# A change to a kernel

A Trainium2 kernel in Tile. Each change is traced through the code before it is run; then its result is given, and at the end why.

## The inputs

From the reference program:

~~~python
D_MODEL = 1024
BATCH = 1
SEQ = 512
DEPTH = 2
CHUNK = 64
N_MEM = 256
D_MIX = D_MODEL
D_A = D_MIX // 2
D_B = D_MIX - D_A
HGRN_KDIM = 128
HGRN_HEADS = D_A // HGRN_KDIM
HGRN_VDIM = D_A // HGRN_HEADS
POOL_WINDOWS = (2, 4, 8, 16)
POOL_GROUPS = len(POOL_WINDOWS)
POOL_CH = D_B // POOL_GROUPS
D_IN = 4 * D_A + D_B
D_FF = ((8 * D_MODEL // 3) + 127) // 128 * 128
XA_HEADS = 4
XA_HEAD_DIM = D_MODEL // XA_HEADS
EPS = 1e-6
kernel_name = 'hymba_hgrn2_pool_macaron_memxattn'
_drawn_inputs = setup_inputs
def setup_inputs(seed: int = 0) -> dict:
    key = jax.random.key(seed)
    ks = jax.random.split(key, 24)
    f32 = jnp.float32
    def nrm(k, shape, scale):
        return jax.random.normal(k, shape, f32) * scale
    def gain(k, shape):
        return 1.0 + 0.1 * jax.random.normal(k, shape, f32)
    L, D, F = DEPTH, D_MODEL, D_FF
    return {
        'x': nrm(ks[0], (BATCH, SEQ, D), 1.0),
        'mem': nrm(ks[1], (BATCH, N_MEM, D), 1.0),
        'ffn1_norm': gain(ks[2], (L, D)),
        'ffn1_w1': nrm(ks[3], (L, D, F), D ** -0.5),
        'ffn1_w3': nrm(ks[4], (L, D, F), D ** -0.5),
        'ffn1_w2': nrm(ks[5], (L, F, D), F ** -0.5),
        'mix_norm': gain(ks[6], (L, D)),
        'w_in': nrm(ks[7], (L, D, D_IN), D ** -0.5),
        'lb_logits': nrm(ks[8], (L, D_A), 1.0),
        'hgrn_norm': gain(ks[9], (L, D_A)),
        'pool_w': nrm(ks[10], (L, POOL_GROUPS, POOL_CH, POOL_CH), POOL_CH ** -0.5),
        'pool_scale': gain(ks[11], (L, D_B)),
        'w_out': nrm(ks[12], (L, D_MIX, D), D_MIX ** -0.5),
        'xa_norm': gain(ks[13], (L, D)),
        'mem_norm': gain(ks[14], (L, D)),
        'xa_wq': nrm(ks[15], (L, D, D), D ** -0.5),
        'xa_wkv': nrm(ks[16], (L, D, 2 * D), D ** -0.5),
        'xa_wo': nrm(ks[17], (L, D, D), D ** -0.5),
        'ffn2_norm': gain(ks[18], (L, D)),
        'ffn2_w1': nrm(ks[19], (L, D, F), D ** -0.5),
        'ffn2_w3': nrm(ks[20], (L, D, F), D ** -0.5),
        'ffn2_w2': nrm(ks[21], (L, F, D), F ** -0.5),
        'final_norm': gain(ks[22], (D,)),
    }
def setup_inputs(seed=0):
    import zlib
    import numpy as np
    out = dict(_drawn_inputs(seed))
    spreads = {}
    factors = {'xa_norm': 4.622, 'mem_norm': 3.164}
    for name, (base, spread) in spreads.items():
        noise = np.random.default_rng([zlib.crc32(name.encode()), seed]).standard_normal(out[name].shape)
        drawn = base * np.exp(spread * noise) if base else spread * noise
        out[name] = __import__('jax').numpy.asarray(drawn.astype(out[name].dtype))
    for name, factor in factors.items():
        out[name] = (out[name] * factor).astype(out[name].dtype)
    return out
~~~

## The kernel

This version passes the check below. Parts that the changes do not touch are left out, as marked.

~~~python
from contextlib import ExitStack
import concourse.bass as bass
import concourse.tile as tile
from concourse import mybir
from concourse.masks import make_identity
from concourse._compat import with_exitstack
F32 = mybir.dt.float32
F32R = mybir.dt.float32r
I32 = mybir.dt.int32
AF = mybir.ActivationFunctionType
ALU = mybir.AluOpType
AX = mybir.AxisListType
P = 128
D = 1024
T = 512
M = 256
L = 2
NK = D // P
NT = T // P
DA = 512
H = 4
FF = 2816
NJ = FF // P
# ... lines 24 to 30 stand in the diff
    nc = tc.nc
    pe, act, dve, pool = nc.tensor, nc.scalar, nc.vector, nc.gpsimd
    const = ctx.enter_context(tc.tile_pool(name="const", bufs=1))
    wp = ctx.enter_context(tc.tile_pool(name="wp", bufs=3))
    hp = ctx.enter_context(tc.tile_pool(name="hp", bufs=16))
    sp = ctx.enter_context(tc.tile_pool(name="sp", bufs=19))
    tp = ctx.enter_context(tc.tile_pool(name="tp", bufs=2))
    sm = ctx.enter_context(tc.tile_pool(name="sm", bufs=3))
    pacc = ctx.enter_context(tc.tile_pool(name="pacc", bufs=4, space=bass.MemoryType.PSUM))
    pp = ctx.enter_context(tc.tile_pool(name="pp", bufs=4, space=bass.MemoryType.PSUM))
    def acc_tile():
# ... lines 42 to 149 stand in the diff
        mss = sm.tile([P, 2], F32, tag="mss", name="mss", bufs=1)
        for i in range(2):
            t = s_tile([P, D], F32, "mraw")
            nc.scalar.dma_start(t, ap["mem"][0, i * P:(i + 1) * P, :])
            junk = s_tile([P, D], F32, "mjunk")
            act.activation(junk, t, AF.Square, accum_out=mss[:, i:i + 1])
            mr.append(t)
        mrs = sm.tile([P, 2], F32, tag="mrs", name="mrs", bufs=1)
        dve.tensor_scalar(mss, mss, 1.0 / D, EPS, op0=ALU.mult, op1=ALU.add)
# ... lines 159 to 164 stand in the diff
                for i in range(2):
# ... lines 166 to 182 stand in the diff
                self.sq = s
            else:
# ... lines 185 to 220 stand in the diff
                for c, e in todo:
                    a = (whl[0][:, e, c * P:(c + 1) * P], whl[1][:, e, c * P:(c + 1) * P])
                    mm3(accs[c], a, parts[g[e]], start=gi == 0 and e == 0, stop=last and e == n - 1)
# ... lines 224 to 279 stand in the diff
        def levels():
            tot = f
            for m in (1, 2, 4, 8, 16, 32, 64, 128, 256):
                nb = T // (2 * m)
                tots = [None, None]
                for g in range(2):
                    if m == 1:
                        for hh in range(2):
                            ps = ps_tile()
                            for i in range(NT):
                                sl = slice(i * P, (i + 1) * P)
                                pe.matmul(ps[:, sl], kg[g][:, hh, sl], q[g][:, hh, sl], start=True, stop=True)
                            dve.tensor_tensor(atd[g][:, hh], ps.rearrange("p (i t) -> p i t", t=P),
                                              ident.rearrange("p (o t) -> p o t", o=1).broadcast_to([P, NT, P]), op=ALU.mult)
                            yield
                    if m <= 32:
                        ps = ps_tile()
                        for hh in range(2):
                            for i in range(NT):
                                sl = slice(i * P, (i + 1) * P)
                                rhs = qf[g][:, hh, sl].rearrange("p (b e j) -> p b e j", e=2, j=m)[:, :, 1, :]
                                o = ps[:, (hh * NT + i) * 64:(hh * NT + i + 1) * 64]
                                pe.matmul(o, kg[g][:, hh, sl], rhs, start=True, stop=True)
                        for hh in range(2):
                            o = atd[g][:, hh].rearrange("p i (b e j) -> p i b e j", e=2, j=m)
                            src = ps[:, hh * 256:(hh + 1) * 256].rearrange("p (i b j) -> p i b j", i=NT, j=m)
# ... lines 306 to 312 stand in the diff
                            for i in range(NT):
                                a = kg[g][:, hh, i * P:i * P + 64]
                                b = qf[g][:, hh, i * P + 64:(i + 1) * P]
# ... lines 316 to 322 stand in the diff
                            off[2 * g + hh] = s_tile([P, 768], F32, "off")
                            for e in range(2):
                                a = kg[g][:, hh, 2 * e * P:(2 * e + 1) * P]
                                b = qf[g][:, hh, (2 * e + 1) * P:(2 * e + 2) * P]
                                pe.matmul(ps[:, (hh * 2 + e) * P:(hh * 2 + e + 1) * P], a, b, start=True, stop=True)
# ... lines 328 to 334 stand in the diff
                            for e in range(2):
# ... lines 336 to 342 stand in the diff
                        qv = qf[g].rearrange("p h (b e j) -> p h b e j", e=2, j=m)
                        for hh in range(2):
                            dve.tensor_tensor(kv[:, hh, :, 0, :], kv[:, hh, :, 0, :],
                                              tv[:, hh, :, 1:2].broadcast_to([P, nb, m]), op=ALU.mult)
                            dve.tensor_tensor(qv[:, hh, :, 1, :], qv[:, hh, :, 1, :],
                                              tv[:, hh, :, 0:1].broadcast_to([P, nb, m]), op=ALU.mult)
# ... lines 349 to 354 stand in the diff
            for _ in range(n):
                next(lev, None)
        step(2)
# ... lines 358 to 364 stand in the diff
            act.activation(t3, t1, AF.Sigmoid)
            pool.tensor_tensor(sg[h // 2][:, h % 2], t1, t3, op=ALU.mult)
# ... lines 367 to 375 stand in the diff
                    sl = slice(i * P, (i + 1) * P)
                    mm3(accs[i], (norm.h[k][0][:, sl], norm.h[k][1][:, sl]), (wh[:, e], wl[:, e]),
                        start=k == 0, stop=k == NK - 1)
            step(2)
# ... lines 380 to 389 stand in the diff
            for t in (u, sa, sb):
                pool.memset(t[:, :16], 0.0)
            dve.tensor_tensor(u[:, 16:], ps, r, op=ALU.mult)
            src, dst, w_ = u, sa, 1
            while w_ < win:
# ... lines 395 to 415 stand in the diff
            col = [0, 384, 640]
            for i in range(NT):
                if i < 3:
# ... lines 419 to 448 stand in the diff
            t = s_tile([P, 2, 2, M], F32R, "mn")
            for e in range(2):
                k = 2 * k2 + e
                split(t[:, 0, e], t[:, 1, e], memT[:, k], scale=vcol("mem_norm", l, k))
                mn.append((t[:, 0, e], t[:, 1, e]))
# ... lines 454 to 468 stand in the diff
        sr = sm.tile([P, NT], F32, tag="sr", name="sr", bufs=2)
        dve.tensor_scalar(sr, norm.col, XSCALE, None, op0=ALU.mult)
        pr = []
        for i in range(NT):
            sl = slice(i * P, (i + 1) * P)
            pi = s_tile([P, XH, M], F32, "p")
            mx = sm.tile([P, XH], F32, tag="mx", name="mx")
            su = sm.tile([P, XH], F32, tag="su", name="su")
            for hp_ in range(2):
                ps = ps_tile()
                for hh in range(2):
                    h = 2 * hp_ + hh
                    for c in range(2):
                        x = qT[2 * h + c]
                        mm3(ps[:, hh * M:(hh + 1) * M], (x[0][:, sl], x[1][:, sl]), kT[2 * h + c], start=c == 0, stop=c == 1)
                dve.reduce_max(mx[:, 2 * hp_:2 * hp_ + 2], ps.rearrange("p (h m) -> p h m", m=M), axis=AX.X)
                nb_ = mx[:, 2 * hp_:2 * hp_ + 2]
                dve.tensor_scalar(nb_, nb_, sr[:, i:i + 1], -1.0, op0=ALU.mult, op1=ALU.mult)
                for hh in range(2):
                    h = 2 * hp_ + hh
                    act.activation(pi[:, h], ps[:, hh * M:(hh + 1) * M], AF.Exp, bias=mx[:, h:h + 1], scale=sr[:, i:i + 1],
                                   accum_out=su[:, h:h + 1])
            dve.reciprocal(su, su)
            for h in range(XH):
                dve.tensor_scalar(pi[:, h], pi[:, h], su[:, h:h + 1], None, op0=ALU.mult)
            pr.append(pi)
# ... lines 495 to 557 stand in the diff
_OUTS = [((1, 512, 1024), 'float32')]
def kernel(**inputs):
    import numpy as _np
    import concourse.bacc as _bacc
    import concourse.tile as _tile
    from concourse import mybir as _mybir
    from concourse.bass_utils import run_bass_kernel_spmd as _run
    nc = _bacc.Bacc("TRN2", target_bir_lowering=False, num_devices=1)
    arrays, args = {}, {}
    for name in _INS:
        a = _np.ascontiguousarray(inputs[name])
        arrays[f"in_{name}_dram"] = a
        args[name] = nc.dram_tensor(f"in_{name}_dram", a.shape, _mybir.dt.from_np(a.dtype), kind="ExternalInput").ap()
    outs = []
    for i, (shape, dtype) in enumerate(_OUTS):
        dt = _mybir.dt.from_np(_np.dtype(dtype))
        outs.append(nc.dram_tensor(f"out_{i}_dram", shape, dt, kind="ExternalOutput").ap())
# ... lines 575 to 578 left out
~~~

## The check

Each version is built for the chip and then run in the instruction-level simulator with its race detector on. The run must end, and the outputs must be finite and agree with the reference within bounds. A version can fail by a data race, a semaphore race, a deadlock, NaN or inf, wrong values, a read of memory that it has not written, or a refusal by the build. The simulator fills memory that was never written with NaN and refuses most reads of bytes that still belong to an earlier tile. Tile gives a tile its slot at its first write; tiles of one tag take their slots in the order in which the code first writes them, while other ready work may be reordered; a deadlock over slots is found when the kernel is built.

## Change 1, to the kernel above

~~~diff
--- before.py
+++ after.py
@@ -24,7 +24,7 @@
 EPS = 1e-6
 XH = 4
 XSCALE = 256.0 ** -0.5
-VECS = [("ffn1_norm", 8), ("mix_norm", 8), ("xa_norm", 8), ("mem_norm", 8), ("ffn2_norm", 8),
+VECS = [("mix_norm", 8), ("xa_norm", 8), ("mem_norm", 8), ("ffn2_norm", 8),
         ("hgrn_norm", 4), ("pool_scale", 4), ("lb_logits", 4)]
 @with_exitstack
 def trunk_kernel(ctx: ExitStack, tc: tile.TileContext, ap: dict, out: bass.AP):
@@ -42,108 +42,164 @@
         return pacc.tile([P, 512], F32, tag="acc", name="acc")
     def ps_tile():
         return pp.tile([P, 512], F32, tag="ps", name="ps")
-    def h_tile(dt=F32R):
-        return hp.tile([P, 512], dt, tag="h", name="h")
+    def h_tile():
+        return hp.tile([P, 512], F32R, tag="h", name="h")
     def s_tile(shape, dt, name):
         return sp.tile(shape, dt, tag="s", name=name)
-    def split(hi, lo, src, scale=None, src2=None):
+    def split(hi, lo, src, scale=None):
         if scale is None:
             act.copy(hi, src)
             dve.tensor_tensor(lo, src, hi.bitcast(F32), op=ALU.subtract)
         else:
             act.activation(hi, src, AF.Copy, scale=scale)
             dve.scalar_tensor_tensor(lo, src, scale, hi.bitcast(F32), op0=ALU.mult, op1=ALU.subtract)
-    def load_w(src, shape):
-        n = 1
-        for s in shape[1:]:
-            n *= s
-        raw = wp.tile([P, 1024], F32, tag="raw", name="raw", bufs=4)
-        hi = wp.tile([P, 1024], F32R, tag="whi", name="whi")
-        lo = wp.tile([P, 1024], F32R, tag="wlo", name="wlo")
-        rv = raw[:, :n]
-        if len(shape) == 3:
-            rv = rv.rearrange("p (a b) -> p a b", b=shape[2])
-        nc.sync.dma_start(rv, src)
-        split(hi[:, :n], lo[:, :n], raw[:, :n])
-        hv, lv = hi[:, :n], lo[:, :n]
-        if len(shape) == 3:
-            hv = hv.rearrange("p (a b) -> p a b", b=shape[2])
-            lv = lv.rearrange("p (a b) -> p a b", b=shape[2])
-        return hv, lv
     def mm3(o, a, b, start, stop):
         pe.matmul(o, a[0], b[0], start=start, stop=False)
         pe.matmul(o, a[0], b[1], start=False, stop=False)
         pe.matmul(o, a[1], b[0], start=False, stop=stop)
+    class Weights:
+        RAW, HL = 4, 3
+        def __init__(self):
+            self.src, self.raw, self.hl, self.at = [], {}, {}, 0
+        def cols(self, w, c):
+            self.src.append((w.rearrange("(k p) f -> p k f", p=P)[:, :, c * P:(c + 1) * P], NK, P))
+        def rows(self, w, k, n, lo, hi):
+            self.src.append((w.rearrange("(k p) d -> p k d", p=P)[:, k:k + n, lo:hi], n, hi - lo))
+        def project(self, w, nk, order=None):
+            for half in range(2):
+                for g in groups(nk, order):
+                    self.rows(w, g[0], len(g), half * 512, (half + 1) * 512)
+        def load(self, i):
+            if i < len(self.src) and i not in self.raw:
+                src, a, b = self.src[i]
+                t = wp.tile([P, 1024], F32, tag="raw", name="raw", bufs=self.RAW)
+                nc.sync.dma_start(t[:, :a * b].rearrange("p (a b) -> p a b", b=b), src)
+                self.raw[i] = t
+        def cut(self, i):
+            if i < len(self.src) and i not in self.hl:
+                self.load(i)
+                _, a, b = self.src[i]
+                hi = wp.tile([P, 1024], F32R, tag="whi", name="whi", bufs=self.HL)
+                lo = wp.tile([P, 1024], F32R, tag="wlo", name="wlo", bufs=self.HL)
+                n = a * b
+                split(hi[:, :n], lo[:, :n], self.raw[i][:, :n])
+                self.hl[i] = tuple(t[:, :n].rearrange("p (a b) -> p a b", b=b) for t in (hi, lo))
+        def next(self):
+            i = self.at
+            self.at += 1
+            for j in range(i, i + self.HL):
+                self.cut(j)
+            for j in range(i, i + self.HL + self.RAW):
+                self.load(j)
+            return self.hl.pop(i)
+    def groups(nk, order=None):
+        order = list(order or range(nk))
+        return [order[i:i + 2] for i in range(0, nk, 2)]
+    wts = Weights()
+    MIX_OUT = [6, 7, 4, 5, 0, 1, 2, 3]
+    POOL_ORDER = [3, 2, 1, 0]
+    for l in range(L):
+        for w1, w3, w2 in (("ffn1_w1", "ffn1_w3", "ffn1_w2"), ("ffn2_w1", "ffn2_w3", "ffn2_w2")):
+            for half in range(2):
+                n = NJ // 2
+                for j in range(half * n, (half + 1) * n):
+                    wts.cols(ap[w1][l], j)
+                    wts.cols(ap[w3][l], j)
+                wts.project(ap[w2][l][half * n * P:(half + 1) * n * P, :], n)
+            if w1 == "ffn1_w1":
+                for c in (4, 5, 6, 7, 0, 1, 2, 3, 12, 13, 14, 15):
+                    wts.cols(ap["w_in"][l], c)
+                for k in range(0, NK, 2):
+                    wts.rows(ap["w_in"][l], k, 2, 2 * DA, 3 * DA)
+                for g in POOL_ORDER:
+                    wts.cols(ap["w_in"][l], 16 + g)
+                wts.project(ap["w_out"][l], NK, MIX_OUT)
+                for c in range(NK):
+                    wts.cols(ap["xa_wkv"][l], c)
+                for c in range(NK):
+                    wts.cols(ap["xa_wq"][l], c)
+                for k in range(NK):
+                    wts.rows(ap["xa_wkv"][l], k, 1, D, 2 * D)
+                wts.project(ap["xa_wo"][l], NK)
+    xT = [const.tile([P, T], F32, name=f"xT{d}") for d in range(NK)]
+    vraw1 = s_tile([16, P], F32, "vraw1")
+    nc.scalar.dma_start(vraw1, ap["ffn1_norm"].rearrange("l (r c) -> (l r) c", c=P))
+    xr = []
+    for c in range(4):
+        t = s_tile([P, NT, 256], F32, "xraw")
+        nc.sync.dma_start(t, ap["x"][0].rearrange("(i p) d -> p i d", p=P)[:, :, c * 256:(c + 1) * 256])
+        xr.append(t)
+        if c == 1:
+            wts.load(0)
+    wts.load(1)
     ident = const.tile([P, P], F32, name="ident")
     make_identity(nc, ident)
     ones = const.tile([P, P], F32, name="ones")
     pool.memset(ones, 1.0)
     nhalf = const.tile([P, 4], F32, name="nhalf")
     pool.memset(nhalf, -0.5)
-    masks = {}
-    for m in (1, 2, 4, 8, 16, 32):
-        nb = 64 // m
-        mk = const.tile([P, 64], F32, name=f"mask{m}")
-        mv = mk.rearrange("p (b i) -> p b i", i=m)
-        pool.memset(mk, 1.0)
-        pool.affine_select(out=mv, in_=mv, compare_op=ALU.is_ge, fill=0.0, base=0,
-                           pattern=[[-2 * m, nb], [0, m]], channel_multiplier=1)
-        pool.affine_select(out=mv, in_=mv, compare_op=ALU.is_ge, fill=0.0, base=m - 1,
-                           pattern=[[2 * m, nb], [0, m]], channel_multiplier=-1)
-        masks[m] = mk.bitcast(I32)
-    cnt = const.tile([P, 16], F32, name="cnt")
-    cnt_i = const.tile([P, 16], I32, name="cnt_i")
-    pool.iota(cnt_i, pattern=[[1, 16]], base=1, channel_multiplier=0)
-    dve.tensor_copy(cnt, cnt_i)
-    dve.reciprocal(cnt, cnt)
-    vraw = sm.tile([P, P], F32, tag="vraw", name="vraw", bufs=1)
-    pool.memset(vraw, 0.0)
+    vec1 = const.tile([P, 16], F32, name="vec1")
+    vps = ps_tile()
+    pe.transpose(vps[:, :16], vraw1, ident[:16, :16])
+    dve.tensor_copy(vec1, vps[:, :16])
+    vec = const.tile([P, P], F32, name="vec")
     vrow = {}
-    at = 0
-    for name, n in VECS:
-        for l in range(L):
-            vrow[name, l] = at
-            at += n
-        nc.scalar.dma_start(vraw[at - L * n:at, :], ap[name].rearrange("l (r c) -> (l r) c", c=P))
-    vrow["final_norm", 0] = at
-    nc.scalar.dma_start(vraw[at:at + 8, :], ap["final_norm"].rearrange("(r c) -> r c", c=P))
-    at += 8
-    vec = const.tile([P, P], F32, name="vec")
-    vps = ps_tile()
-    pe.transpose(vps[:, :P], vraw, ident)
-    dve.tensor_copy(vec, vps[:, :P])
     def vcol(name, l, i):
+        if name == "ffn1_norm":
+            return vec1[:, 8 * l + i:8 * l + i + 1]
         c = vrow[name, l] + i
         return vec[:, c:c + 1]
+    def turn_x(d):
+        ps = ps_tile()
+        for i in range(NT):
+            pe.transpose(ps[:, i * P:(i + 1) * P], xr[d // 2][:, i, (d % 2) * P:(d % 2 + 1) * P], ident)
+        dve.tensor_copy(xT[d], ps)
+    masks = {}
+    cnt = const.tile([P, 16], F32, name="cnt")
     lbt = const.tile([P, L, H], F32, name="lbt")
     olb = const.tile([P, L, H], F32, name="olb")
-    lg = [vec[:, vrow["lb_logits", l]:vrow["lb_logits", l] + H] for l in range(L)]
-    lmx = sm.tile([P, H], F32, tag="lmx", name="lmx", bufs=1)
-    le = sm.tile([P, L, H], F32, tag="le", name="le", bufs=1)
-    lsum = sm.tile([P, H], F32, tag="lsum", name="lsum", bufs=1)
-    dve.tensor_tensor(lmx, lg[0], lg[1], op=ALU.max)
-    for l in range(L):
-        dve.tensor_tensor(le[:, l], lg[l], lmx, op=ALU.subtract)
-    act.activation(le, le, AF.Exp)
-    dve.tensor_tensor(lsum, le[:, 0], le[:, 1], op=ALU.add)
-    dve.reciprocal(lsum, lsum)
-    for l in range(L):
-        dve.tensor_tensor(le[:, l], le[:, l], lsum, op=ALU.mult)
-    dve.tensor_tensor(lbt[:, 0], le[:, 0], le[:, 0], op=ALU.subtract)
-    dve.tensor_tensor(lsum, le[:, 0], le[:, 1], op=ALU.add)
-    dve.tensor_tensor(lbt[:, 1], lsum, le[:, 0], op=ALU.subtract)
-    dve.tensor_scalar(olb, lbt, -1.0, 1.0, op0=ALU.mult, op1=ALU.add)
-    xT = [const.tile([P, T], F32, name=f"xT{d}") for d in range(NK)]
-    xr = []
-    for i in range(NT):
-        t = s_tile([P, D], F32, "xraw")
-        nc.sync.dma_start(t, ap["x"][0, i * P:(i + 1) * P, :])
-        xr.append(t)
-    for d in range(NK):
-        ps = ps_tile()
-        for i in range(NT):
-            pe.transpose(ps[:, i * P:(i + 1) * P], xr[i][:, d * P:(d + 1) * P], ident)
-        dve.tensor_copy(xT[d], ps)
+    def constants():
+        for m in (1, 2, 4, 8, 16, 32):
+            nb = 64 // m
+            mk = const.tile([P, 64], F32, name=f"mask{m}")
+            mv = mk.rearrange("p (b i) -> p b i", i=m)
+            pool.memset(mk, 1.0)
+            pool.affine_select(out=mv, in_=mv, compare_op=ALU.is_ge, fill=0.0, base=0,
+                               pattern=[[-2 * m, nb], [0, m]], channel_multiplier=1)
+            pool.affine_select(out=mv, in_=mv, compare_op=ALU.is_ge, fill=0.0, base=m - 1,
+                               pattern=[[2 * m, nb], [0, m]], channel_multiplier=-1)
+            masks[m] = mk.bitcast(I32)
+        cnt_i = sm.tile([P, 16], I32, tag="cnt_i", name="cnt_i", bufs=1)
+        pool.iota(cnt_i, pattern=[[1, 16]], base=1, channel_multiplier=0)
+        dve.tensor_copy(cnt, cnt_i)
+        dve.reciprocal(cnt, cnt)
+        vraw = s_tile([P, P], F32, "vraw")
+        pool.memset(vraw, 0.0)
+        at = 0
+        for name, n in VECS:
+            for l in range(L):
+                vrow[name, l] = at
+                at += n
+            nc.scalar.dma_start(vraw[at - L * n:at, :], ap[name].rearrange("l (r c) -> (l r) c", c=P))
+        vps = ps_tile()
+        pe.transpose(vps[:, :P], vraw, ident)
+        dve.tensor_copy(vec, vps[:, :P])
+        lg = [vec[:, vrow["lb_logits", l]:vrow["lb_logits", l] + H] for l in range(L)]
+        lmx = sm.tile([P, H], F32, tag="lmx", name="lmx", bufs=1)
+        le = sm.tile([P, L, H], F32, tag="le", name="le", bufs=1)
+        lsum = sm.tile([P, H], F32, tag="lsum", name="lsum", bufs=1)
+        dve.tensor_tensor(lmx, lg[0], lg[1], op=ALU.max)
+        for l in range(L):
+            dve.tensor_tensor(le[:, l], lg[l], lmx, op=ALU.subtract)
+        act.activation(le, le, AF.Exp)
+        dve.tensor_tensor(lsum, le[:, 0], le[:, 1], op=ALU.add)
+        dve.reciprocal(lsum, lsum)
+        for l in range(L):
+            dve.tensor_tensor(le[:, l], le[:, l], lsum, op=ALU.mult)
+        dve.tensor_tensor(lbt[:, 0], le[:, 0], le[:, 0], op=ALU.subtract)
+        dve.tensor_tensor(lsum, le[:, 0], le[:, 1], op=ALU.add)
+        dve.tensor_tensor(lbt[:, 1], lsum, le[:, 0], op=ALU.subtract)
+        dve.tensor_scalar(olb, lbt, -1.0, 1.0, op0=ALU.mult, op1=ALU.add)
     memT = const.tile([P, NK, M], F32, name="memT")
     def prepare_mem():
         mr = []
@@ -159,6 +215,7 @@
         pool.tensor_tensor(mrs, mss, nhalf[:, :2], op=ALU.pow)
         for i in range(2):
             dve.tensor_scalar(mr[i], mr[i], mrs[:, i:i + 1], None, op0=ALU.mult)
+        yield
         for d2 in range(NK // 2):
             ps = ps_tile()
             for e in range(2):
@@ -166,17 +223,38 @@
                     d = 2 * d2 + e
                     pe.transpose(ps[:, e * M + i * P:e * M + (i + 1) * P], mr[i][:, d * P:(d + 1) * P], ident)
             dve.tensor_copy(memT[:, 2 * d2:2 * d2 + 2, :], ps.rearrange("p (a b) -> p a b", b=M))
+            if d2 % 2:
+                yield
+    def col_rsqrt(sq, inv, tag):
+        ps = acc_tile()
+        for i in range(NT):
+            pe.matmul(ps[:, i:i + 1], sq[:, i * P:(i + 1) * P], ones[:, 0:1], start=True, stop=True)
+        v = sm.tile([P, NT], F32, tag="v", name="v")
+        dve.tensor_scalar(v, ps[:, :NT], inv, EPS, op0=ALU.mult, op1=ALU.add)
+        col = sm.tile([P, NT], F32, tag=tag, name=tag)
+        pool.tensor_tensor(col, v, nhalf, op=ALU.pow)
+        return col
+    def diagonals(col):
+        dg = tp.tile([P, NT, P], F32, tag="sqa", name="dg")
+        for i in range(NT):
+            dve.tensor_scalar(dg[:, i], ident, col[:, i:i + 1], None, op0=ALU.mult)
+        return dg
+    def col_to_row(dg):
+        pr = acc_tile()
+        pe.matmul(pr, ones, dg.rearrange("p a b -> p (a b)"), start=True, stop=True)
+        return pr
     class Norm:
-        def __init__(self, gain, l, row=True, parts=True):
-            self.gain, self.l, self.row, self.parts = gain, l, row, parts
+        def __init__(self, gain, l, row=True):
+            self.gain, self.l, self.row = gain, l, row
             self.h = [None] * NK
             self.sq = None
-            self.n = 0
+            self.ticks = 0
+            self.waiting = []
+            self.r = self.col = None
         def add(self, d):
-            if self.parts:
-                hi, lo = h_tile(), h_tile()
-                split(hi, lo, xT[d], scale=vcol(self.gain, self.l, d))
-                self.h[d] = (hi, lo)
+            hi, lo = h_tile(), h_tile()
+            split(hi, lo, xT[d], scale=vcol(self.gain, self.l, d))
+            self.h[d] = (hi, lo)
             s = tp.tile([P, T], F32, tag="sq", name="sq")
             act.activation(s, xT[d], AF.Square)
             if self.sq is None:
@@ -185,36 +263,33 @@
                 a = tp.tile([P, T], F32, tag="sqa", name="sqa")
                 pool.tensor_tensor(a, self.sq, s, op=ALU.add)
                 self.sq = a
-            self.n += 1
-            if self.n == NK:
-                self.finish()
-        def finish(self):
-            ps = ps_tile()
-            for i in range(NT):
-                pe.matmul(ps[:, i:i + 1], self.sq[:, i * P:(i + 1) * P], ones[:, 0:1], start=True, stop=True)
-            v = sm.tile([P, NT], F32, tag="v", name="v")
-            dve.tensor_scalar(v, ps[:, :NT], 1.0 / D, EPS, op0=ALU.mult, op1=ALU.add)
-            self.col = sm.tile([P, NT], F32, tag="rcol", name="rcol")
-            pool.tensor_tensor(self.col, v, nhalf, op=ALU.pow)
-            if self.row:
-                dg = tp.tile([P, NT, P], F32, tag="sqa", name="dg")
-                for i in range(NT):
-                    dve.tensor_scalar(dg[:, i], ident, self.col[:, i:i + 1], None, op0=ALU.mult)
-                pr = ps_tile()
-                pe.matmul(pr, ones, dg.rearrange("p a b -> p (a b)"), start=True, stop=True)
+        def tick(self):
+            self.ticks += 1
+            if self.ticks == 2:
+                self.col = col_rsqrt(self.sq, 1.0 / D, "rcol")
+                if self.row:
+                    self.dg = diagonals(self.col)
+            if self.ticks == 3 and self.row:
+                pr = col_to_row(self.dg)
                 self.r = tp.tile([P, T], F32, tag="rrow", name="rrow")
                 act.copy(self.r, pr)
-    def project(w, nk, parts, f, after, order=None, per=2):
-        order = list(order or range(nk))
-        groups = [order[i:i + per] for i in range(0, nk, per)]
-        wv = w.rearrange("(k p) d -> p k d", p=P)
+                for fn in self.waiting:
+                    fn()
+        def then(self, fn):
+            if self.r is None:
+                self.waiting.append(fn)
+            else:
+                fn()
+    def project(nk, parts, f, after, order=None, tiles=(ps_tile, acc_tile), between=()):
+        gs = groups(nk, order)
+        between = list(between)
+        late = []
         for half in range(2):
-            accs = [acc_tile() for _ in range(4)]
-            for gi, g in enumerate(groups):
-                whl = []
+            accs = [tiles[half]() for _ in range(4)]
+            for gi, g in enumerate(gs):
+                whl = wts.next()
                 n = len(g)
-                whl = load_w(wv[:, g[0]:g[0] + n, half * 512:(half + 1) * 512], [P, n, 512])
-                last = gi == len(groups) - 1
+                last = gi == len(gs) - 1
                 todo = [(c, e) for e in range(n) for c in range(4)]
                 if last:
                     todo = [(c, e) for c in range(4) for e in range(n)]
@@ -224,56 +299,76 @@
                     if last and e == n - 1:
                         d = half * 4 + c
                         dve.scalar_tensor_tensor(xT[d], accs[c], f, xT[d], op0=ALU.mult, op1=ALU.add)
+                        if half:
+                            after(d)
+                        else:
+                            late.append(d)
+                if between:
+                    between.pop(0)()
+                if half:
+                    for d in late[:2]:
                         after(d)
-    def col_chunk(w, c):
-        return load_w(w.rearrange("(k p) f -> p k f", p=P)[:, :, c * P:(c + 1) * P], [P, NK, P])
-    def col_matmul(ps, whl, parts, n=T):
+                    late = late[2:]
+    def col_matmul(ps, parts, n=T, before=None):
+        whl = wts.next()
         for k in range(NK):
+            if before:
+                before(k)
             mm3(ps[:, :n], (whl[0][:, k, :], whl[1][:, k, :]), parts[k], start=k == 0, stop=k == NK - 1)
-    def ffn(l, w1, w3, w2, norm, after):
+    def ffn(norm, after, before=None, between=None):
+        n = NJ // 2
         for half in range(2):
             a = []
-            for jj in range(NJ // 2):
-                j = half * (NJ // 2) + jj
-                c1 = col_chunk(w1[l], j)
+            for jj in range(n):
                 p1 = ps_tile()
-                col_matmul(p1, c1, norm.h)
+                col_matmul(p1, norm.h, before=before if half == 0 and jj == 0 else None)
+                norm.tick()
                 t1 = tp.tile([P, T], F32, tag="t1", name="t1")
-                dve.tensor_tensor(t1, p1, norm.r, op=ALU.mult)
-                act.activation(t1, t1, AF.Silu)
-                c3 = col_chunk(w3[l], j)
+                def left(p1=p1, t1=t1):
+                    dve.tensor_tensor(t1, p1, norm.r, op=ALU.mult)
+                    act.activation(t1, t1, AF.Silu)
+                norm.then(left)
                 p3 = ps_tile()
-                col_matmul(p3, c3, norm.h)
+                col_matmul(p3, norm.h)
+                norm.tick()
                 t3 = tp.tile([P, T], F32, tag="t3", name="t3")
-                dve.tensor_tensor(t3, p3, norm.r, op=ALU.mult)
-                pool.tensor_tensor(t3, t1, t3, op=ALU.mult)
                 ahl = s_tile([P, 2, T], F32R, "ahl")
-                split(ahl[:, 0], ahl[:, 1], t3)
+                def right(p3=p3, t1=t1, t3=t3, ahl=ahl):
+                    dve.tensor_tensor(t3, p3, norm.r, op=ALU.mult)
+                    pool.tensor_tensor(t3, t1, t3, op=ALU.mult)
+                    split(ahl[:, 0], ahl[:, 1], t3)
+                norm.then(right)
                 a.append((ahl[:, 0], ahl[:, 1]))
-            n = NJ // 2
-            project(w2[l][half * n * P:(half + 1) * n * P, :], n, a, 0.5,
-                    after if half else (lambda d: None))
+                if between:
+                    next(between, None)
+            if half and after is None:
+                return a
+            project(n, a, 0.5, after if half else (lambda d: None))
     def mix(l, norm, after):
-        w = ap["w_in"][l]
-        r = norm.r
         f = [s_tile([P, 2, T], F32, "f") for _ in range(2)]
         kg = [s_tile([P, 2, T], F32, "kg") for _ in range(2)]
         q = [s_tile([P, 2, T], F32, "q") for _ in range(2)]
         qf = [s_tile([P, 2, T], F32, "qf") for _ in range(2)]
         atd = [s_tile([P, 2, NT, P], F32, "atd") for _ in range(2)]
+        pw = s_tile([P, 4, P], F32, "pw")
+        nc.sync.dma_start(pw, ap["pool_w"][l].rearrange("g c d -> c g d"))
         for h in range(H):
             ps = ps_tile()
-            col_matmul(ps, col_chunk(w, 4 + h), norm.h)
-            z = tp.tile([P, T], F32, tag="t1", name="z")
-            sn = tp.tile([P, T], F32, tag="t3", name="sn")
-            dve.tensor_tensor(z, ps, r, op=ALU.mult)
-            act.activation(sn, z, AF.Sigmoid, scale=-1.0)
-            act.activation(z, z, AF.Sigmoid)
-            dve.tensor_scalar(f[h // 2][:, h % 2], z, olb[:, l, h:h + 1], lbt[:, l, h:h + 1], op0=ALU.mult, op1=ALU.add)
-            dve.tensor_scalar(kg[h // 2][:, h % 2], sn, olb[:, l, h:h + 1], None, op0=ALU.mult)
+            col_matmul(ps, norm.h)
+            norm.tick()
+            def forget(h=h, ps=ps):
+                z = tp.tile([P, T], F32, tag="t1", name="z")
+                sn = tp.tile([P, T], F32, tag="t3", name="sn")
+                dve.tensor_tensor(z, ps, norm.r, op=ALU.mult)
+                act.activation(sn, z, AF.Sigmoid, scale=-1.0)
+                act.activation(z, z, AF.Sigmoid)
+                dve.tensor_scalar(f[h // 2][:, h % 2], z, olb[:, l, h:h + 1], lbt[:, l, h:h + 1], op0=ALU.mult, op1=ALU.add)
+                dve.tensor_scalar(kg[h // 2][:, h % 2], sn, olb[:, l, h:h + 1], None, op0=ALU.mult)
+            norm.then(forget)
+        r = norm.r
         for h in range(H):
             ps = ps_tile()
-            col_matmul(ps, col_chunk(w, h), norm.h)
+            col_matmul(ps, norm.h)
             dve.tensor_tensor(q[h // 2][:, h % 2], ps, r, op=ALU.mult)
             pool.tensor_tensor(qf[h // 2][:, h % 2], q[h // 2][:, h % 2], f[h // 2][:, h % 2], op=ALU.mult)
         off = [None] * H
@@ -306,7 +401,6 @@
                             mk = masks[m].rearrange("p (b j) -> p b j", j=m)
                             for i in range(NT):
                                 dve.copy_predicated(o[:, i, :, 1, :], mk, src[:, i])
-                        yield
                     elif m == 64:
                         ps = ps_tile()
                         for hh in range(2):
@@ -316,7 +410,6 @@
                                 pe.matmul(ps[0:64, (hh * NT + i) * 64:(hh * NT + i + 1) * 64], a, b, start=True, stop=True)
                         dve.tensor_copy(atd[g][0:64, :, :, 64:128].rearrange("p h i t -> p (h i) t"),
                                         ps[0:64, :].rearrange("p (x t) -> p x t", t=64))
-                        yield
                     elif m == 128:
                         ps = ps_tile()
                         for hh in range(2):
@@ -328,7 +421,6 @@
                         for hh in range(2):
                             act.copy(off[2 * g + hh][:, 0:128], ps[:, hh * 256:hh * 256 + 128])
                             act.copy(off[2 * g + hh][:, 640:768], ps[:, hh * 256 + 128:hh * 256 + 256])
-                        yield
                     else:
                         for hh in range(2):
                             ps = ps_tile()
@@ -336,7 +428,6 @@
                                 pe.matmul(ps[:, e * 256:(e + 1) * 256], kg[g][:, hh, e * P:(e + 1) * P],
                                           qf[g][:, hh, 256:512], start=True, stop=True)
                             act.copy(off[2 * g + hh][:, 128:640], ps)
-                        yield
                     if m < 256:
                         tv = tot[g].rearrange("p h (b e) -> p h b e", e=2)
                         kv = kg[g].rearrange("p h (b e j) -> p h b e j", e=2, j=m)
@@ -349,6 +440,7 @@
                         nt_ = s_tile([P, 2, nb], F32, "tot") if m == 1 else sm.tile([P, 2, nb], F32, tag=f"tot{m}", name="tot", bufs=2)
                         dve.tensor_tensor(nt_, tv[:, :, :, 0], tv[:, :, :, 1], op=ALU.mult)
                         tots[g] = nt_
+                    yield
                 tot = tots
         lev = levels()
         def step(n=1):
@@ -358,7 +450,7 @@
         sg = [s_tile([P, 2, T], F32, "sg") for _ in range(2)]
         for h in range(H):
             ps = ps_tile()
-            col_matmul(ps, col_chunk(w, 12 + h), norm.h)
+            col_matmul(ps, norm.h)
             t1 = tp.tile([P, T], F32, tag="t1", name="gz")
             t3 = tp.tile([P, T], F32, tag="t3", name="gs")
             dve.tensor_tensor(t1, ps, r, op=ALU.mult)
@@ -367,9 +459,8 @@
             step(2)
         v = [s_tile([P, 2, DA], F32, "v") for _ in range(2)]
         accs = [acc_tile() for _ in range(NT)]
-        wv = w.rearrange("(k p) f -> p k f", p=P)
         for k2 in range(NK // 2):
-            wh, wl = load_w(wv[:, 2 * k2:2 * k2 + 2, 2 * DA:3 * DA], [P, 2, DA])
+            wh, wl = wts.next()
             for e in range(2):
                 k = 2 * k2 + e
                 for i in range(NT):
@@ -380,10 +471,11 @@
         for i in range(NT):
             dve.tensor_scalar(v[i // 2][:, i % 2], accs[i], norm.col[:, i:i + 1], None, op0=ALU.mult)
         parts = [None] * NK
-        for g in range(4):
+        pts = {}
+        for g in POOL_ORDER:
             win = 2 ** (g + 1)
             ps = ps_tile()
-            col_matmul(ps, col_chunk(w, 16 + g), norm.h)
+            col_matmul(ps, norm.h)
             u = tp.tile([P, 16 + T], F32, tag="u", name="u", bufs=1)
             sa = tp.tile([P, 16 + T], F32, tag="sa", name="sa", bufs=1)
             sb = tp.tile([P, 16 + T], F32, tag="sb", name="sb", bufs=1)
@@ -395,21 +487,22 @@
                 pool.tensor_tensor(dst[:, 16:], src[:, 16:], src[:, 16 - w_:16 + T - w_], op=ALU.add)
                 src, dst = dst, (sb if dst is sa else sa)
                 w_ *= 2
-            pt = tp.tile([P, T], F32, tag="t1", name="pt")
+            pt = tp.tile([P, T], F32, tag="t1" if g % 2 else "t3", name="pt")
             dve.scalar_tensor_tensor(pt, src[:, 16:], 1.0 / win, u[:, 16:], op0=ALU.mult, op1=ALU.subtract)
             dve.tensor_tensor(pt[:, :win], src[:, 16:16 + win], cnt[:, :win], op=ALU.mult)
             dve.tensor_tensor(pt[:, :win], pt[:, :win], u[:, 16:16 + win], op=ALU.subtract)
-            pw = sm.tile([P, P], F32, tag="pw", name="pw", bufs=2)
-            nc.sync.dma_start(pw, ap["pool_w"][l, g])
-            ps2 = ps_tile()
-            pe.matmul(ps2, pw, pt, start=True, stop=True)
-            hi, lo = h_tile(), h_tile()
-            split(hi, lo, ps2, scale=vcol("pool_scale", l, g))
-            parts[4 + g] = (hi, lo)
-            step(2)
+            pts[g] = pt
+            step(1)
         for _ in lev:
             pass
-        for h in range(H):
+        def pooled(g):
+            ps = ps_tile()
+            pe.matmul(ps, pw[:, g], pts[g], start=True, stop=True)
+            hi, lo = h_tile(), h_tile()
+            split(hi, lo, ps, scale=vcol("pool_scale", l, g))
+            parts[4 + g] = (hi, lo)
+        o, sq, dg = [None] * H, [None] * H, [None] * H
+        def read(h):
             ps = ps_tile()
             d0 = atd[h // 2][:, h % 2]
             vs = [v[i // 2][:, i % 2, h * P:(h + 1) * P] for i in range(NT)]
@@ -419,30 +512,22 @@
                     n = (3 - i) * P
                     pe.matmul(ps[:, (i + 1) * P:], vs[i], off[h][:, col[i]:col[i] + n], start=i == 0, stop=False)
                 pe.matmul(ps[:, i * P:(i + 1) * P], vs[i], d0[:, i], start=False, stop=i == NT - 1)
-            sq = tp.tile([P, T], F32, tag="sq", name="osq")
-            act.activation(sq, ps, AF.Square)
-            o = tp.tile([P, T], F32, tag="t1", name="o")
-            dve.scalar_tensor_tensor(o, ps, vcol("hgrn_norm", l, h), sg[h // 2][:, h % 2], op0=ALU.mult, op1=ALU.mult)
-            ro = row_rsqrt(sq, 1.0 / P)
-            dve.tensor_tensor(o, o, ro, op=ALU.mult)
+            sq[h] = tp.tile([P, T], F32, tag="sq", name="osq")
+            act.activation(sq[h], ps, AF.Square)
+            o[h] = tp.tile([P, T], F32, tag="t1" if h % 2 else "t3", name="o")
+            dve.scalar_tensor_tensor(o[h], ps, vcol("hgrn_norm", l, h), sg[h // 2][:, h % 2], op0=ALU.mult, op1=ALU.mult)
+        def scale(h):
+            dg[h] = diagonals(col_rsqrt(sq[h], 1.0 / P, "ocol"))
+        def emit(h):
+            pr = col_to_row(dg[h])
+            dve.tensor_tensor(o[h], o[h], pr, op=ALU.mult)
             hi, lo = h_tile(), h_tile()
-            split(hi, lo, o)
+            split(hi, lo, o[h])
             parts[h] = (hi, lo)
-        project(ap["w_out"][l], NK, parts, 1.0, after, order=[4, 5, 6, 7, 0, 1, 2, 3])
-    def row_rsqrt(sq, inv):
-        ps = ps_tile()
-        for i in range(NT):
-            pe.matmul(ps[:, i:i + 1], sq[:, i * P:(i + 1) * P], ones[:, 0:1], start=True, stop=True)
-        v = sm.tile([P, NT], F32, tag="v", name="v")
-        dve.tensor_scalar(v, ps[:, :NT], inv, EPS, op0=ALU.mult, op1=ALU.add)
-        col = sm.tile([P, NT], F32, tag="ocol", name="ocol")
-        pool.tensor_tensor(col, v, nhalf, op=ALU.pow)
-        dg = tp.tile([P, NT, P], F32, tag="sqa", name="dg")
-        for i in range(NT):
-            dve.tensor_scalar(dg[:, i], ident, col[:, i:i + 1], None, op0=ALU.mult)
-        pr = ps_tile()
-        pe.matmul(pr, ones, dg.rearrange("p a b -> p (a b)"), start=True, stop=True)
-        return pr
+        pooled(3), pooled(2), read(0), pooled(1), read(1), scale(0), pooled(0), read(2), scale(1), emit(0)
+        read(3), scale(2), emit(1)
+        project(NK, parts, 1.0, after, order=MIX_OUT, tiles=(acc_tile, ps_tile),
+                between=[lambda: (scale(3), emit(2)), lambda: emit(3)])
     def xattn(l, norm, after):
         mn = []
         for k2 in range(NK // 2):
@@ -454,15 +539,17 @@
         kT = []
         for c in range(NK):
             ps = ps_tile()
-            col_matmul(ps, col_chunk(ap["xa_wkv"][l], c), mn, n=M)
+            col_matmul(ps, mn, n=M)
             if c % 2 == 0:
                 t = s_tile([P, 2, 2, M], F32R, "kT")
             split(t[:, 0, c % 2], t[:, 1, c % 2], ps[:, :M])
             kT.append((t[:, 0, c % 2], t[:, 1, c % 2]))
+            if c % 3 == 2:
+                norm.tick()
         qT = []
         for c in range(NK):
             ps = ps_tile()
-            col_matmul(ps, col_chunk(ap["xa_wq"][l], c), norm.h)
+            col_matmul(ps, norm.h)
             t = s_tile([P, 2, T], F32R, "qT")
             split(t[:, 0], t[:, 1], ps)
             qT.append((t[:, 0], t[:, 1]))
@@ -495,63 +582,109 @@
         v = [(s_tile([P, D], F32R, "vh"), s_tile([P, D], F32R, "vl")) for _ in range(2)]
         accs = [acc_tile() for _ in range(4)]
         for k in range(NK):
-            wh, wl = load_w(ap["xa_wkv"][l][k * P:(k + 1) * P, D:2 * D], [P, D])
-            for i in range(2):
-                sl = slice(i * P, (i + 1) * P)
-                for hf in range(2):
-                    cs = slice(hf * 512, (hf + 1) * 512)
-                    mm3(accs[2 * i + hf], (mn[k][0][:, sl], mn[k][1][:, sl]), (wh[:, cs], wl[:, cs]), start=k == 0, stop=k == NK - 1)
-        for i in range(2):
+            wh, wl = wts.next()
+            last = k == NK - 1
             for hf in range(2):
                 cs = slice(hf * 512, (hf + 1) * 512)
-                split(v[i][0][:, cs], v[i][1][:, cs], accs[2 * i + hf])
+                for i in range(2):
+                    sl = slice(i * P, (i + 1) * P)
+                    mm3(accs[2 * hf + i], (mn[k][0][:, sl], mn[k][1][:, sl]), (wh[:, 0, cs], wl[:, 0, cs]),
+                        start=k == 0, stop=last)
+                    if last:
+                        split(v[i][0][:, cs], v[i][1][:, cs], accs[2 * hf + i])
         parts = []
-        for h in range(XH):
-            pT = []
+        pT = {}
+        def turn(h):
+            pT[h] = []
             for mc in range(2):
                 ps = ps_tile()
                 for i in range(NT):
                     pe.transpose(ps[:, i * P:(i + 1) * P], pr[i][:, h, mc * P:(mc + 1) * P], ident)
                 t = s_tile([P, 2, T], F32R, "pT")
                 split(t[:, 0], t[:, 1], ps)
-                pT.append((t[:, 0], t[:, 1]))
+                pT[h].append((t[:, 0], t[:, 1]))
+        def read(h):
             for dc in range(2):
-                ps = ps_tile()
+                ps = acc_tile()
                 cs = slice(h * 256 + dc * P, h * 256 + (dc + 1) * P)
                 for mc in range(2):
-                    mm3(ps, (v[mc][0][:, cs], v[mc][1][:, cs]), pT[mc], start=mc == 0, stop=mc == 1)
+                    mm3(ps, (v[mc][0][:, cs], v[mc][1][:, cs]), pT[h][mc], start=mc == 0, stop=mc == 1)
                 hi, lo = h_tile(), h_tile()
                 split(hi, lo, ps)
                 parts.append((hi, lo))
-        project(ap["xa_wo"][l], NK, parts, 1.0, after)
+        turn(0), turn(1), read(0), turn(2), read(1), turn(3), read(2), read(3)
+        project(NK, parts, 1.0, after)
+    def finish(a):
+        n = len(a)
+        gain = s_tile([P, D], F32, "gain")
+        nc.scalar.dma_start(gain, ap["final_norm"].rearrange("(o d) -> o d", o=1).broadcast_to([P, D]))
+        y = [s_tile([P, D], F32, "y") for _ in range(NT)]
+        ss = sm.tile([P, NT, 2], F32, tag="fss", name="fss", bufs=1)
+        for i in range(NT):
+            for hf in range(2):
+                ps = ps_tile()
+                for c in range(4):
+                    pe.transpose(ps[:, c * P:(c + 1) * P], xT[hf * 4 + c][:, i * P:(i + 1) * P], ident)
+                act.copy(y[i][:, hf * 512:(hf + 1) * 512], ps)
+        gs = groups(n)
+        tiles = (acc_tile, ps_tile)
+        for half in range(2):
+            cs = slice(half * 512, (half + 1) * 512)
+            accs = [tiles[half]() for _ in range(NT)]
+            for gi, g in enumerate(gs):
+                whl = wts.next()
+                last = gi == len(gs) - 1
+                todo = [(i, e) for e in range(len(g)) for i in range(NT)]
+                if last:
+                    todo = [(i, e) for i in range(NT) for e in range(len(g))]
+                for i, e in todo:
+                    sl = slice(i * P, (i + 1) * P)
+                    x = a[g[e]]
+                    mm3(accs[i], (x[0][:, sl], x[1][:, sl]), (whl[0][:, e], whl[1][:, e]),
+                        start=gi == 0 and e == 0, stop=last and e == len(g) - 1)
+                    if last and e == len(g) - 1:
+                        yi = y[i][:, cs]
+                        dve.scalar_tensor_tensor(yi, accs[i], 0.5, yi, op0=ALU.mult, op1=ALU.add)
+                        sq = tp.tile([P, 512], F32, tag="sq", name="fsq")
+                        act.activation(sq, yi, AF.Square, accum_out=ss[:, i, half:half + 1])
+                        (dve if half else pool).tensor_tensor(yi, yi, gain[:, cs], op=ALU.mult)
+                        if half:
+                            v = sm.tile([P, 1], F32, tag="fv", name="fv")
+                            dve.tensor_tensor(v, ss[:, i, 0:1], ss[:, i, 1:2], op=ALU.add)
+                            dve.tensor_scalar(v, v, 1.0 / D, EPS, op0=ALU.mult, op1=ALU.add)
+                            col = sm.tile([P, 1], F32, tag="fcol", name="fcol")
+                            pool.tensor_tensor(col, v, nhalf[:, 0:1], op=ALU.pow)
+                            act.activation(y[i][:, :512], y[i][:, :512], AF.Copy, scale=col)
+                            dve.tensor_scalar(yi, yi, col, None, op0=ALU.mult)
+                            nc.sync.dma_start(out[0, sl, :], y[i])
     norm = Norm("ffn1_norm", 0)
-    for d in range(NK):
-        norm.add(d)
-    prepare_mem()
+    def enter(k):
+        for d in {0: (0, 1, 2, 3), 2: (4, 5), 4: (6, 7)}.get(k, ()):
+            turn_x(d)
+            norm.add(d)
+    def early():
+        yield
+        yield
+        constants()
+        yield
+        yield from prepare_mem()
     for l in range(L):
         nxt = Norm("mix_norm", l)
-        ffn(l, ap["ffn1_w1"], ap["ffn1_w3"], ap["ffn1_w2"], norm, nxt.add)
+        if l == 0:
+            ffn(norm, nxt.add, before=enter, between=early())
+        else:
+            ffn(norm, nxt.add)
         norm, nxt = nxt, Norm("xa_norm", l, row=False)
         mix(l, norm, nxt.add)
         norm, nxt = nxt, Norm("ffn2_norm", l)
         xattn(l, norm, nxt.add)
         norm = nxt
-        nxt = Norm("ffn1_norm", l + 1) if l + 1 < L else Norm("final_norm", 0, row=False, parts=False)
-        ffn(l, ap["ffn2_w1"], ap["ffn2_w3"], ap["ffn2_w2"], norm, nxt.add)
-        norm = nxt
-    xg = []
-    for d in range(NK):
-        t = h_tile(F32)
-        dve.tensor_scalar(t, xT[d], vcol("final_norm", 0, d), None, op0=ALU.mult)
-        xg.append(t)
-    for i in range(NT):
-        o = s_tile([P, D], F32, "o")
-        for hf in range(2):
-            ps = ps_tile()
-            for c in range(4):
-                pe.transpose(ps[:, c * P:(c + 1) * P], xg[hf * 4 + c][:, i * P:(i + 1) * P], ident)
-            dve.tensor_scalar(o[:, hf * 512:(hf + 1) * 512], ps, norm.col[:, i:i + 1], None, op0=ALU.mult)
-        nc.sync.dma_start(out[0, i * P:(i + 1) * P, :], o)
+        if l + 1 < L:
+            nxt = Norm("ffn1_norm", l + 1)
+            ffn(norm, nxt.add)
+            norm = nxt
+        else:
+            finish(ffn(norm, None))
 _INS = ['x', 'mem', 'ffn1_norm', 'ffn1_w1', 'ffn1_w3', 'ffn1_w2', 'mix_norm', 'w_in', 'lb_logits', 'hgrn_norm', 'pool_w',
         'pool_scale', 'w_out', 'xa_norm', 'mem_norm', 'xa_wq', 'xa_wkv', 'xa_wo', 'ffn2_norm', 'ffn2_w1', 'ffn2_w3',
         'ffn2_w2', 'final_norm']
~~~

### Trace

1. The hunks in order.
- `VECS` loses `ffn1_norm`. `final_norm` also leaves `vraw`.
- `load_w` is replaced by `Weights`, a queue with tags `raw` (4), `whl`-type tags `whi` and `wlo` (3 each).
- Start: `vraw1`, `vec1`, `xraw` as [P, 4, 256], `turn_x`, and a deferred `constants()`.
- `prepare_mem` becomes a generator.
- `col_rsqrt` and `col_to_row` take PSUM from `acc_tile()`. `diagonals` uses tag `sqa`.
- `Norm` gets `tick` and `then`.
- `project` gets `tiles` and `between`, and calls `after` only in half 1.
- `ffn` and `mix` defer their readers of `norm.r`.
- `pw` becomes an `s` tile. The pool groups run 3, 2, 1, 0. `read`, `scale` and `emit` are staggered around `project`.
- `xattn` takes weights from the queue and ticks in its kT loop. `turn` and `read` are staggered.
- `finish` writes the output. The driver loop follows.

2. Does the weight queue match its consumers? FFN: 11 pairs w1, w3, then 2 × 6 row groups, the last one row block long; `ffn` calls `next` 22 times, then `project` 12 times. Mix: columns 4..7, 0..3, 12..15, four row pairs, 16+3 down to 16+0, then `w_out` in `MIX_OUT`. `mix` consumes in that order. `xattn`: 8 wkv, 8 wq, 8 rows of [1, 1024], then wo. `finish` asks by half and group, as `project` queued it. The orders agree.

3. Can the lookahead run out of slots? At `next()` number i, `cut` covers i..i+2. Entry i+2 needs the slot of i-1, whose matmuls are already in the code. Loads reach i+6, and raws i..i+2 are already read by their splits, so i+3..i+6 occupy four slots. This closes.

4. Is anything at the start read before it is written? In the first `col_matmul`, `before(0)` turns and adds d=0..3, `before(2)` adds 4 and 5, `before(4)` adds 6 and 7. Each `parts[k]` is looked up after its `add`, since `parts` is the list `norm.h`. `xr[d // 2][:, i, (d % 2) * P:...]` matches the 256-column load. `vec1` column `8 * l + i` matches the `(l r)` rows. `early()` reaches `constants()` at jj=2 and ends the memory work by jj=5, before any `vcol("mix_norm", ...)`, which first comes in `project` of half 1. `vraw` uses 64 + 24 = 88 rows. Nothing is read too early.

5. Does the deferral in `ffn` block PSUM? jj=0 holds p1 and p3. Tick 2 makes `col`. At jj=1 the new p1 is the third `ps` tile, and tick 3 runs `col_to_row`, then the waiting readers. Three of four `ps` slots are held and the norm works in `acc`, where no group is open. In `mix`, `forget` waits likewise until h=2. Closed by `if self.ticks == 3 and self.row:`.

6. The `s` tag (19 slots) in `mix`. `pw`'s DMA is the first write in code order, with 11 `ahl` tiles at most ahead of it. Late in `mix`, kg, q, qf, atd, pw, off, sg, v hold 2+2+2+2+1+4+2+2 = 17. `f` and the first totals are freed at m=1 and m=2. In `finish`, 11 `ahl` + gain + 4 `y` = 16. Both fit.

7. Tags `t1`, `t3` in the tail of `mix`. pts 3 and 1 hold `t1`, pts 2 and 0 hold `t3`. `pooled(2)` precedes `read(0)` (t3), `pooled(3)` precedes `read(1)` (t1), `pooled(0)` precedes `read(2)` (t3), `pooled(1)` precedes `read(3)` (t1). Tag `sq`: osq 0 and 1, `scale(0)` before `read(2)`, `scale(1)` before `read(3)`. Tag `sqa`: dg 0 and 1, `emit(0)` before `scale(2)`, `emit(1)` before `scale(3)`. SBUF tags close.

8. The PSUM tags in the same tail. The call is `project(NK, parts, 1.0, after, order=MIX_OUT, tiles=(acc_tile, ps_tile), between=[lambda: (scale(3), emit(2)), lambda: emit(3)])`. Half 0 runs `accs = [tiles[half]() for _ in range(4)]`, so `tiles[0]` is `acc_tile`: four tiles of tag `acc`. The pool is `pacc` with `bufs=4`. Is there a slot left for what `between` calls?

9. Half 0 by hand, groups [6,7], [4,5], [0,1], [2,3].
- Group 0: `todo` runs c=0..3 with e=0, so all four accs get their first write with `start=gi == 0 and e == 0`. All four `acc` slots are taken.
- Then `between.pop(0)()` runs `scale(3)`, which is `col_rsqrt(sq[3], ...)`. Its first line is `ps = acc_tile()`, and its first write `pe.matmul(ps[:, i:i + 1], ...)` needs a fifth `acc` slot.
- `emit(2)` then calls `col_to_row(dg[2])` with `pr = acc_tile()`, a sixth tile. `emit(3)` after group 1 asks for a seventh tile.
- Groups 1 and 2 only accumulate into the four accs.
- Group 3 reads `parts[2]` and `parts[3]`.

10. Who frees an acc? Only its last reader, `dve.scalar_tensor_tensor(xT[d], accs[c], f, xT[d], ...)`, under `if last and e == n - 1`, after group 3. Group 3 for c=0 reads `parts[2]`, split from `o[2]` after `dve.tensor_tensor(o[h], o[h], pr, op=ALU.mult)`, where `pr` is the `acc` tile of `emit(2)`. That tile waits for a slot, the slot waits for group 3, and group 3 waits for `emit(2)`. This is a cycle.

11. Could reordering break it? Tiles of one tag are first written in code order, so the tiles of `scale(3)` and `emit(2)` cannot precede the four accs, whose first writes stand in group 0. Hoisting ready work does not help, since group 3 needs `parts[2]` as data. Earlier `acc` users (`scale(0..2)`, `emit(0)`, `emit(1)`) are finished readers and lend nothing beyond the four slots. The `ps` tag has its own pool and cannot serve. The cycle holds on every schedule.

12. Remaining places. `xattn` calls `project` with the default tiles and no `between`. Its v `accs` are split before `read` takes `acc_tile()`. The `h` tag in half 1 of `mix`: groups 0 and 1 each release four tiles for two `after` calls. `after(6)` waits for the c=3 matmuls, which do not need it. `finish` uses (acc, ps) without nested `acc` use, its squares precede the gain multiply, and `ss` gets both halves before `v`. SBUF shrinks: `pw` (2 × 512 bytes) and `vraw` leave `sm`, while `vec1` and the small `fss`, `fv` and `fcol` tiles add less.

13. Weighing. Values, weight order and SBUF tags trace clean. The one fault is the `acc` cycle in `mix` at l=0, certain and independent of timing. A slot deadlock is found when the kernel is built, so it comes before any numerical comparison. The forecast is a deadlock over the four `pacc` slots.

Verdict before the run: it deadlocks (chance of passing: 3 in 100).

### Result

The version deadlocked.

~~~text
DeadlockException: Deadlock detected!
Tile sb_11387 (needed by I-11390, InstMemset from kernel.py::483) is waiting for a slot of tag 'sb' (without tag= or offset=, a tile's tag is its name) of pool 'tp' (bufs=1); all of that tag's slots are held by sb_11324.
Tile sa_11386 (needed by I-11389, InstMemset from kernel.py::483) is waiting for a slot of tag 'sa' (without tag= or offset=, a tile's tag is its name) of pool 'tp' (bufs=1); all of that tag's slots are held by sa_11323.
Tile u_11385 (needed by I-11388, InstMemset from kernel.py::483) is waiting for a slot of tag 'u' (without tag= or offset=, a tile's tag is its name) of pool 'tp' (bufs=1); all of that tag's slots are held by u_11322.
Tile acc_3996 (needed by I-3997, InstMatmult from kernel.py::231) is waiting for a slot of tag 'acc' (without tag= or offset=, a tile's tag is its name) of pool 'pacc' (bufs=4); all of that tag's slots are held by acc_3962, acc_3963, acc_3964, acc_3965.
Tile whi_4242 (needed by I-4244, InstTensorCopy from kernel.py::51) is waiting for a slot of tag 'whi' (without tag= or offset=, a tile's tag is its name) of pool 'wp' (bufs=3); all of that tag's slots are held by whi_4017, whi_4166, whi_4212.
Tile ps_4328 (needed by I-4335, InstMatmult from kernel.py::57) is waiting for a slot of tag 'ps' (without tag= or offset=, a tile's tag is its name) of pool 'pp' (bufs=4); all of that tag's slots are held by ps_4118, ps_4119, ps_4120, ps_4121.
Tile raw_4246 (needed by I-4247, InstDMACopy from kernel.py::76) is waiting for a slot of tag 'raw' (without tag= or offset=, a tile's tag is its name) of pool 'wp' (bufs=4); all of that tag's slots are held by raw_4088, raw_4126, raw_4170, raw_4216.
If the tiles on a line above must be live at the same time, raise bufs= for their tag or give some of them another tag.
  line 708, in kernel: with _tile.TileContext(nc) as tc:
~~~

## Trying a fix

Steps 8 to 11 found it: acc_3962 to acc_3965 are the four half-0 accumulators, and acc_3996, wanted by I-3997 at line 231, is `scale(3)`'s tile. The whi, raw, ps, u, sa and sb lines are work queued behind. Half 0 must leave `acc` free.

~~~diff
--- before.py
+++ after.py
@@ -527,5 +527,5 @@
         pooled(3), pooled(2), read(0), pooled(1), read(1), scale(0), pooled(0), read(2), scale(1), emit(0)
         read(3), scale(2), emit(1)
-        project(NK, parts, 1.0, after, order=MIX_OUT, tiles=(acc_tile, ps_tile),
+        project(NK, parts, 1.0, after, order=MIX_OUT,
                 between=[lambda: (scale(3), emit(2)), lambda: emit(3)])
     def xattn(l, norm, after):
~~~

The default puts half 0 in `ps` and half 1 in `acc`. Both `between` calls fall in half 0, so their three `acc` tiles find free slots. The four `ps` slots come back from `pooled` and `read`, whose readers need nothing from the projection; the half-1 accumulators start after `emit(3)`. No tile or byte is added. The remaining risk is a fault hidden behind the deadlock, such as the tight `h` tag, though its releases trace through. Chance of passing: 88 in 100.

The patched version passed the check.

The run confirms that, with half 0 in `ps`, the `acc` cycle is gone and nothing hidden fails the check; the patched version was not run on a chip. It cures the fault and gives up the swapped tile order, so half 0 now shares `ps` with `pooled` and `read`. "Half 0 must leave `acc` free" is too strong: by the code, `scale` and `emit` could take `ps_tile()` instead, leaving half 0 in `acc`.

## Why change 1 failed

The rule comes from the check's text: a tile gets its slot at its first write, and tiles of one tag are first written in code order. An accumulator keeps its slot until its last reader, so work on which that reader depends cannot ask for the same tag when such accumulators hold all of its slots.

The earlier kernel had finished all `parts` before `project`, and its `row_rsqrt` used `ps_tile()`, apart from the accumulators in `acc`.

On a chip. The build stops while the instructions are being ordered, so no program exists and nothing reaches a chip.

The trace in hindsight. Steps 8 to 11 decided it, and they hold. Step 10 closes the cycle through `parts[2]`; the blocked tile named in the message is that of `scale(3)`, which step 9 listed first and which closes the same way through `parts[3]`. Step 6 overcounts: `q` has its last reader in the `m == 1` matmul, so it no longer holds slots once `off` is written, and the late count is 15 rather than 17; its conclusion that the tiles fit is unchanged. The patched version passed with the weight queue, the deferred norm readers and the SBUF tags unchanged, so the build and the simulator found no fault in what steps 2 to 7 and 12 cover.

To carry over. When work is interleaved between the groups of an open accumulation, count the PSUM tiles of each tag that the inserted calls hold at once on top of the accumulators already written. If the tag has too few slots for both and the last group needs the results of those calls, no order of instructions frees a slot.
